# A change to a kernel

A Trainium2 kernel in raw Bass. Each change is traced through the code before it is run; then its result is given, and at the end why.

## The inputs

From the reference program:

~~~python
D_MODEL = 1024
BATCH = 1
SEQ = 256
DEPTH = 2
HEAD_DIM = 64
ATT_WIDTH = D_MODEL // 2
ATT_HEADS = ATT_WIDTH // HEAD_DIM
SG_WIDTH = D_MODEL // 4
SG_GROUPS = 4
SG_GROUP_DIM = SG_WIDTH // SG_GROUPS
CONV_WIDTH = D_MODEL // 4
MIX_WIDTH = ATT_WIDTH + SG_WIDTH + CONV_WIDTH
Q_OFF = 0
K_OFF = Q_OFF + ATT_WIDTH
V_OFF = K_OFF + ATT_WIDTH
SGU_OFF = V_OFF + ATT_WIDTH
SGV_OFF = SGU_OFF + SG_WIDTH
CA_OFF = SGV_OFF + SG_WIDTH
CG_OFF = CA_OFF + CONV_WIDTH
IN_COLS = CG_OFF + CONV_WIDTH
MOBA_BLOCK = 256
MOBA_TOPK = 3
Q_CHUNK = 128
SG_CHUNK = 128
CONV_TAPS = 31
ROPE_THETA = 10000.0
N_EXPERTS = 16
N_EXPERT_GROUPS = 4
EXPERTS_PER_GROUP = N_EXPERTS // N_EXPERT_GROUPS
TOP_K = 2
D_EXPERT = D_MODEL // 2
LN_EPS = 1e-5
NEG = -1e30
DEEPNORM_ALPHA = (2.0 * DEPTH) ** 0.25
DEEPNORM_BETA = (8.0 * DEPTH) ** -0.25
kernel_name = "hymba_moba_gmlp_conformer_grouped_moe"
_drawn_inputs = setup_inputs
def setup_inputs(seed: int = 0) -> dict:
    key = jax.random.key(seed)
    ks = jax.random.split(key, 24)
    f32 = jnp.float32
    nrm = lambda k, shape, sc: jax.random.normal(k, shape, f32) * sc
    gain = lambda k, shape: 1.0 + 0.02 * jax.random.normal(k, shape, f32)
    return {
        "x": jax.random.normal(ks[0], (BATCH, SEQ, D_MODEL), f32),
        "ln_in_g": gain(ks[1], (D_MODEL,)),
        "ln_in_b": nrm(ks[2], (D_MODEL,), 0.02),
        "w_in": nrm(ks[3], (DEPTH, D_MODEL, IN_COLS), D_MODEL ** -0.5),
        "w_out": nrm(ks[4], (DEPTH, MIX_WIDTH, D_MODEL), MIX_WIDTH ** -0.5 * DEEPNORM_BETA),
        "sg_ln_g": gain(ks[5], (DEPTH, SG_WIDTH)),
        "sg_ln_b": nrm(ks[6], (DEPTH, SG_WIDTH), 0.02),
        "sg_w": nrm(ks[7], (DEPTH, SG_GROUPS, SG_CHUNK, SG_CHUNK), SG_CHUNK ** -0.5),
        "sg_b": gain(ks[8], (DEPTH, SG_GROUPS, SG_CHUNK)),
        "conv_w": nrm(ks[9], (DEPTH, CONV_TAPS, CONV_WIDTH), CONV_TAPS ** -0.5),
        "conv_b": nrm(ks[10], (DEPTH, CONV_WIDTH), 0.02),
        "conv_ln_g": gain(ks[11], (DEPTH, CONV_WIDTH)),
        "conv_ln_b": nrm(ks[12], (DEPTH, CONV_WIDTH), 0.02),
        "ln_mix_g": gain(ks[13], (DEPTH, D_MODEL)),
        "ln_mix_b": nrm(ks[14], (DEPTH, D_MODEL), 0.02),
        "w_router": nrm(ks[15], (D_MODEL, N_EXPERTS), D_MODEL ** -0.5),
        "router_bias": nrm(ks[16], (N_EXPERTS,), 0.01),
        "w_gate": nrm(ks[17], (DEPTH, N_EXPERTS, D_MODEL, D_EXPERT), D_MODEL ** -0.5),
        "w_up": nrm(ks[18], (DEPTH, N_EXPERTS, D_MODEL, D_EXPERT), D_MODEL ** -0.5),
        "w_down": nrm(ks[19], (DEPTH, N_EXPERTS, D_EXPERT, D_MODEL), D_EXPERT ** -0.5 * DEEPNORM_BETA),
        "ln_ffn_g": gain(ks[20], (DEPTH, D_MODEL)),
        "ln_ffn_b": nrm(ks[21], (DEPTH, D_MODEL), 0.02),
    }
def setup_inputs(seed=0):
    import zlib
    import numpy as np
    out = dict(_drawn_inputs(seed))
    spreads = {}
    factors = {'sg_ln_g': 14.596,
     'sg_ln_b': 17.202,
     'sg_b': 4.627,
     'conv_b': 3.012,
     'conv_ln_g': 4.413,
     'conv_ln_b': 8.0}
    for name, (base, spread) in spreads.items():
        noise = np.random.default_rng([zlib.crc32(name.encode()), seed]).standard_normal(out[name].shape)
        drawn = base * np.exp(spread * noise) if base else spread * noise
        out[name] = __import__('jax').numpy.asarray(drawn.astype(out[name].dtype))
    for name, factor in factors.items():
        out[name] = (out[name] * factor).astype(out[name].dtype)
    return out
~~~

## The kernel

This version passes the check below. Parts that the changes do not touch are left out, as marked.

~~~python
import math
from contextlib import ExitStack
import numpy as np
import concourse.bass as bass
from concourse import mybir
ALU = mybir.AluOpType
ACT = mybir.ActivationFunctionType
AX_X = mybir.AxisListType.X
AX_XY = mybir.AxisListType.XY
F32 = mybir.dt.float32
BF16 = mybir.dt.bfloat16
I32 = mybir.dt.int32
F32R = mybir.dt.float32r
P = 128
SEQ = 256
TB = SEQ // P
D = 1024
KC = D // P
DEPTH = 2
HD = 64
HEADS = 8
ATT = HEADS * HD
SG = 256
GROUPS = 4
CV = 256
CB = CV // P
TAPS = 31
PAD = TAPS - 1
EXPERTS = 16
EGROUPS = 4
PER_GROUP = EXPERTS // EGROUPS
DE = 512
FC = DE // P
PAIRS = EXPERTS // 2
SLOTS = 64
ROUNDS = SEQ // SLOTS
EPS = 1e-5
NEG = -1e30
ALPHA = (2.0 * DEPTH) ** 0.25
SCALE = HD ** -0.5
BANK = 512
STRIP = 32
UNIT = 4096
RING = 8
SLABS = 5 + 2
PAIR_UNITS = 6
LAYER_UNITS = SLABS + PAIR_UNITS * PAIRS
WHOLE = (1, 2, 3, 4, 5, 6)
SLAB_COLS = [2048, 0, 512, 1536, 1024]
GROUP = 4
TURNS = GROUP * PAIR_UNITS // RING
ITERS = PAIRS // GROUP
assert GROUP * PAIR_UNITS % RING == 0
KEEP_START, KEEP_MIX, KEEP_ROUTER, KEEP_SLOTS = 18, 6, 18, 6
TR_ACT, TR_DVE = 2 * TB, 2 * TB
T_COS, T_SIN, T_IOTA, T_TIE, T_ID, T_FOLD, T_BEFORE, T_MASK = 0, 64, 128, 192, 208, 336, 352, 480
T_COLS = T_MASK + 256
# ... lines 58 to 64 stand in the diff
    t = np.zeros((P, T_COLS), np.float32)
    half = HD // 2
    inv = (10000.0 ** (-np.arange(half, dtype=np.float64) / half)).astype(np.float32)
    ang = np.arange(SEQ, dtype=np.float32)[:, None] * inv[None, :]
    for b in range(TB):
        t[:, T_COS + b * half:T_COS + (b + 1) * half] = np.cos(ang[b * P:(b + 1) * P].astype(np.float64))
        t[:, T_SIN + b * half:T_SIN + (b + 1) * half] = np.sin(ang[b * P:(b + 1) * P].astype(np.float64))
    t[:, T_IOTA:T_IOTA + SLOTS] = 1 + np.arange(SLOTS)
    t[:, T_TIE:T_TIE + 16] = (np.arange(4)[None, :] < np.arange(4)[:, None]).reshape(-1)
    r = np.arange(P)
    t[:, T_ID:T_ID + P] = r[:, None] == r[None, :]
    t[:, T_FOLD:T_FOLD + EXPERTS] = r[:, None] % STRIP == np.arange(EXPERTS)[None, :]
    t[:, T_BEFORE:T_BEFORE + P] = r[:, None] < r[None, :]
    t[:, T_MASK + P:T_MASK + 2 * P] = np.where(r[None, :] > r[:, None], np.float32(NEG), np.float32(0))
    return t
def trunk(nc, x, ln_in_g, ln_in_b, w_in, w_out, sg_ln_g, sg_ln_b, sg_w, sg_b, conv_w, conv_b,
          conv_ln_g, conv_ln_b, ln_mix_g, ln_mix_b, w_router, router_bias, w_gate, w_up, w_down,
          ln_ffn_g, ln_ffn_b, table, out):
    with ExitStack() as ctx:
        def sb(name, shape, dt=F32):
            return ctx.enter_context(nc.sbuf_tensor(name, [P] + shape, dt))
        def sem(name):
            return ctx.enter_context(nc.semaphore(name))
        bank = [ctx.enter_context(nc.psum_tensor(f"bank{i}", [P, BANK], F32)) for i in range(8)]
        ring = sb("ring", [RING, UNIT])
        ring_at = nc.sbuf_base - 4 * RING * UNIT
        h = sb("h", [TB, D])
        acc = h
        mix = sb("mix", [TB, D])
        mix_at = nc.sbuf_base - 4 * TB * D
        normal = mix
        xT_area = sb("xT_area", [KC * SEQ])
        xT = xT_area[:, :].rearrange("p (c t) -> p c t", c=KC)
        xT_at = nc.sbuf_base - 4 * KC * SEQ
        area_a = sb("area_a", [3072])
        area_a_at = nc.sbuf_base - 4 * 3072
        area_b = sb("area_b", [3072])
        area_b_at = nc.sbuf_base - 4 * 3072
        uv = sb("uv", [TB, 2 * SG])
        uv_at = nc.sbuf_base - 4 * TB * 2 * SG
        piece_area = sb("piece_area", [2 * TB * D - TB * 2 * SG])
        v_rows = mix[:, :, 0:ATT]
        glu = sb("glu", [CB, PAD + SEQ])
        conv = mix[:, 0, 0:CB * SEQ].rearrange("p (c t) -> p c t", c=CB)
        ln_par = sb("ln_par", [2, D])
# ... lines 110 to 123 left out
        mask_bf = sb("mask_bf", [2 * P], BF16)
        half_neg = sb("half_neg", [1])
        stats = sb("stats", [TB, 2, 6])
        mv = sb("mv", [TB, 2])
        n_ln = TB + DEPTH * LN_TILES
        var_eps = sb("var_eps", [n_ln])
        rstd = sb("rstd", [n_ln])
        row_max = sb("row_max", [TB, HEADS])
        neg_max = sb("neg_max", [TB, HEADS])
        row_sum = sb("row_sum", [TB, HEADS])
        row_inv = sb("row_inv", [TB, HEADS])
        gsum = sb("gsum", [3, TB * EGROUPS])
        mask_row = sb("mask_row", [TB, EXPERTS], BF16)
        wsum = sb("wsum", [2, TB])
        fullest = sb("fullest", [DEPTH], I32)
        slot = sb("slot", [TB, EXPERTS])
        gate = sb("gate", [TB, EXPERTS])
        slot_gate = sb("slot_gate", [2])
        qk_rows = area_a[:, 0:2048].rearrange("p (b n) -> p b n", b=TB)
        prob0 = area_a[:, 0:1024].rearrange("p (h k) -> p h k", h=HEADS)
        prob1 = area_a[:, 1024:3072].rearrange("p (h k) -> p h k", h=HEADS)
        part_logits = area_a[:, 2560:2816].rearrange("p (b t) -> p b t", b=TB)
        conv_sig = area_a[:, 2048:2560].rearrange("p (c t) -> p c t", c=CB)
        by_cos = [area_b[:, i * 1024:i * 1024 + 512] for i in range(2)]
        by_sin = [area_b[:, i * 1024 + 512:i * 1024 + 1024] for i in range(2)]
        qkT = area_b[:, 0:2048].rearrange("p (i c t) -> p i c t", i=2, c=HEADS // 2)
        probT = area_b[:, :].rearrange("p (g n) -> p g n", g=6)
        pick_w = area_b[:, 0:256].rearrange("p (b s) -> p b s", b=TB)
        silu = area_b[:, 512:1024]
        hid = area_b[:, 1024:1536]
        hidT = area_b[:, 1536:2048].rearrange("p (c s) -> p c s", c=FC)
        unread = area_b[:, 2464:2720]
        sgw_rows = area_a[:, 0:1024].rearrange("p (n s) -> p n s", n=DEPTH * GROUPS)
        taps_rows = area_a[0:DEPTH * TAPS + DEPTH, 1024:1280]
        sgb_rows = area_a[0:DEPTH * GROUPS, 1280:1408]
        orders = area_b[:, 0:3 * P]
        cmp = area_b[:, 2048:2048 + 2 * TB * EXPERTS * PER_GROUP].rearrange("p (i n) -> p i n", i=2)
        rt_e, score, biased, rank, sel = (
            area_b[:, 2304 + 32 * i:2336 + 32 * i].rearrange("p (b e) -> p b e", b=TB) for i in range(5))
        x_hi = nc.alloc_sbuf_tensor_at("x_hi", [P, KC, SEQ], F32R, offset=xT_at)
        x_lo = nc.alloc_sbuf_tensor_at("x_lo", [P, KC, SEQ], F32R, offset=area_b_at)
        w_split = [nc.alloc_sbuf_tensor_at(f"w_split{i}", [P, 2, BANK], F32R,
                                           offset=area_a_at + i * 4096 if i < 3 else area_b_at + 8192)
                   for i in range(SPLITS)]
        xi_hi = nc.alloc_sbuf_tensor_at("xi_hi", [P, KC, SEQ], F32R, offset=uv_at)
# ... lines 169 to 175 stand in the diff
        back = nc.alloc_sbuf_tensor_at("back", [P, TB, P], F32R, offset=area_b_at + 1024)
        n_hi = nc.alloc_sbuf_tensor_at("n_hi", [P, TB, D], F32R, offset=uv_at)
        n_lo = nc.alloc_sbuf_tensor_at("n_lo", [P, TB, D], F32R, offset=uv_at + 4 * TB * D)
        y_hi = nc.alloc_sbuf_tensor_at("y_hi", [P, D], F32R, offset=mix_at)
        y_lo = nc.alloc_sbuf_tensor_at("y_lo", [P, D], F32R, offset=mix_at + 4 * D)
        ident = tab[:, T_ID:T_ID + P]
        iota = tab[:, T_IOTA:T_IOTA + SLOTS]
        fold = tab[:, T_FOLD:T_FOLD + EXPERTS]
        tie = tab[:, T_TIE:T_TIE + 16].rearrange("p (i j) -> p i j", i=4)
        x_in = [sem(f"x_in{b}") for b in range(TB)]
        table_in = sem("table_in")
        setup_in = sem("setup_in")
        small_in = sem("small_in")
        par_in = sem("par_in")
        col_par_in = sem("col_par_in")
        out_done = sem("out_done")
        landed = [sem(f"landed{i}") for i in range(RING)]
        first_half_in = sem("first_half_in")
        used = sem("used")
        casts = sem("casts")
        pool_const = sem("pool_const")
        sgw_masked = sem("sgw_masked")
        setup_pe = sem("setup_pe")
        setup_copied = sem("setup_copied")
        norm_ready = sem("norm_ready")
        h_ready = sem("h_ready")
        result_ready = sem("result_ready")
        ln_var = sem("ln_var")
        ln_rstd = sem("ln_rstd")
        tr_pe = sem("tr_pe")
        tr_act = sem("tr_act")
        tr_dve = sem("tr_dve")
        sig_ready = sem("sig_ready")
        gain_step = sem("gain_step")
        gelu_ready = sem("gelu_ready")
        sgv_ready = sem("sgv_ready")
        conv_step = sem("conv_step")
        glu_ready = sem("glu_ready")
        convT_pe = sem("convT_pe")
        spatial_pe = sem("spatial_pe")
        conv_ln_done = sem("conv_ln_done")
        conv_out = sem("conv_out")
        sg_out = sem("sg_out")
        rot_products = sem("rot_products")
        rot_done = sem("rot_done")
        v0_pe = sem("v0_pe")
        v_ready = sem("v_ready")
# ... lines 223 to 257 left out
        class Pass:
            def __init__(self, name, used_sem, landed_sems, unit0, used0, pair0, rounds):
# ... lines 260 to 265 left out
                self.used = used_sem
# ... lines 267 to 273 left out
        for l in range(DEPTH):
            m = Pass("main", used, landed, l * LAYER_UNITS + SLABS, l * LAYER_UNITS + SLABS, l * PAIRS, 1)
            m.s = main_sems
            more_used = sem(f"more{l}_used")
            more_landed = [sem(f"more{l}_landed{i}") for i in range(RING)]
            o = Pass("more", more_used, more_landed, l * LAYER_UNITS + SLABS, RING, 0, ROUNDS - 1)
            o.s = moe_sems(f"more{l}")
            passes.append((m, o))
        def unit_at(n):
            return ring[:, n % RING, :]
        def wait_unit(pe, n):
            pe.wait_ge(landed[n % RING], 16 * (n // RING + 1))
# ... lines 286 to 289 left out
        def _(sp):
# ... lines 291 to 313 left out
            def load_slab(l, i, n):
                if n >= RING:
                    sp.wait_ge(used, n - RING + 1)
# ... lines 317 to 326 left out
                else:
                    sp.dma_start(dst, src).then_inc(landed[n % RING], 16)
            def load_pairs(l, ps, pairs, rnd, it):
                for j in range(pairs):
                    first = it * (2 * GROUP) + 2 * j
                    for u in range(PAIR_UNITS):
                        k = PAIR_UNITS * j + u
                        turn = rnd * (ITERS * GROUP * PAIR_UNITS) + it * (GROUP * PAIR_UNITS)
                        sp.wait_ge(ps.used, turn + (ps.used0 + k - RING + 1))
                        at = (ps.unit0 + k) % RING
# ... lines 337 to 352 left out
            for l in range(DEPTH):
                main, more = passes[l]
                for i in range(SLABS):
                    load_slab(l, i, l * LAYER_UNITS + i)
# ... lines 357 to 367 left out
                with sp.If(n > SLOTS):
                    sp.wait_ge(used, (l + 1) * LAYER_UNITS)
                    sp.sem_inc(more.used, RING)
# ... lines 371 to 373 left out
                    sp.wait_ge(more.used, RING + (ROUNDS - 1) * PAIRS * PAIR_UNITS)
# ... lines 375 to 379 left out
        def _(pe):
# ... lines 381 to 397 left out
            def turn(src, b):
                for half in range(2):
                    dst = bank[2 * b + half]
                    for c in range(4):
                        mm = pe.transpose(dst[:, c * P:(c + 1) * P], src[:, b, 4 * half + c::KC], ident)
                    mm.then_inc(tr_pe, 1)
            def shift_strips():
                for n in range(DEPTH):
                    for c in range(KC):
                        q = c % 4 * STRIP
                        mm = pe.matmul(bank[5][q:q + STRIP, n:n + 1], w_rt[:, c, :], col_par[:, 2 * n + 1, 1, c:c + 1],
                                       start=c < 4, stop=c >= 4)
                mm.then_inc(shift_pe, 1)
            def wait_xT(l, stage, b):
                pe.wait_ge(tr_act, TR_ACT * l + TB * (stage // 2) + b + 1)
                pe.wait_ge(tr_dve, TR_DVE * l + TB * (stage // 2) + b + 1)
            def block_slab(n, b, dst):
                wait_unit(pe, n)
                w = unit_at(n).rearrange("p (c n) -> p c n", c=KC)
                for c in range(KC):
                    mm = pe.matmul(dst[:, :], xT[:, c, b * P:(b + 1) * P], w[:, c, :],
                                   start=c == 0, stop=c == KC - 1)
                if b == TB - 1:
                    mm.then_inc(used, 1)
                return mm
            def product(l, i, b):
                n, k0 = i // KC, i % KC
                if k0 % 4 == 0:
                    pe.wait_ge(x_lo_ready, 2 * TB * l + TB * (k0 // 4) + b + 1)
                pe.wait_ge(w_lo_ready, 2 * KC * l + i + 1)
                w = w_split[i % SPLITS]
                for k, (x, part) in enumerate(((x_hi, 0), (x_hi, 1), (x_lo, 0))):
                    mm = pe.matmul(bank[4 + 2 * b + n][:, :], x[:, k0, b * P:(b + 1) * P], w[:, part, :],
                                   start=k0 == 0 and k == 0, stop=k0 == KC - 1 and k == 2)
                    if k0 == KC - 1 and b == 0 and k == 0:
                        mm.then_inc(used, 1)
                if b == TB - 1:
                    mm.then_inc(chunk_used, 1)
                return mm
            def in_product(l, i, b):
                n, c = i // KC, i % KC
                if i == 0:
                    pe.wait_ge(xi_hi_ready, TB * l + b + 1)
                    pe.wait_ge(xi_lo_ready, TB * l + b + 1)
                if b == 0:
# ... lines 443 to 457 stand in the diff
                groups_before = rnd * ITERS + it
                def nth(name, j, k=1, per=1):
                    pe.wait_ge(s[name], pairs_before * per + ((ps.pair0 + j) * per + k))
                def nth_group(name, g, k, per):
                    pe.wait_ge(s[name], groups_before * per + ((ps.pair0 // GROUP + g) * per + k))
                def landed_unit(k):
                    at = (ps.unit0 + k) % RING
                    turns = rnd * (ITERS * TURNS * 16) + it * (TURNS * 16)
                    pe.wait_ge(ps.landed[at], turns + 16 * ((ps.load0 + k) // RING + 1))
                    return ring[:, at, :]
                def gather(g, chunks):
                    for c in chunks:
                        if c >= 2:
                            nth_group("xe", g, c - 1, KC)
                        elif c == 0 and g:
                            nth("back", GROUP * g - 1)
                            nth("slot_gate", GROUP * g - 1)
                        for b in range(TB):
                            if c == 0:
                                nth_group("pick", g, b + 1, TB)
                            for part in (n_hi, n_lo):
                                mm = pe.matmul(bank[c % 2][:, :], part[:, b, c::KC], pick[:, b, :],
                                               start=b == 0 and part is n_hi, stop=b == TB - 1 and part is n_lo)
                        mm.then_inc(s["gathered"], 1)
                def turn_pick(j):
                    nth("pick_w", j)
                    for b in range(TB):
                        mm = pe.transpose(bank[j % 2][:, b * P:(b + 1) * P], pick_w[:, b, :], ident)
                    mm.then_inc(s["pick_t"], 1)
                def gate_up(j):
                    g, at = j // GROUP, (j % GROUP) * P
                    if ps.main and j in WHOLE:
                        for m in range(2):
                            w = [landed_unit(PAIR_UNITS * j + 2 * m + e) for e in range(2)]
                            for k in range(KC):
                                if j % GROUP == 0 and m == 0:
                                    if k == 4:
                                        gather(g, range(4, KC))
                                    nth_group("xe", g, k + 1, KC)
                                for e in range(2):
                                    mm = pe.matmul(bank[2 + m][e * SLOTS:(e + 1) * SLOTS, :],
                                                   xe[:, k, at + e * SLOTS:at + (e + 1) * SLOTS],
                                                   w[e][:, k * DE:(k + 1) * DE], start=k == 0, stop=k == KC - 1)
                                    if k == KC - 1:
                                        mm.then_inc(ps.used, 1)
                        return
                    for u in range(4):
# ... lines 505 to 515 left out
                        mm.then_inc(ps.used, 1)
# ... lines 517 to 521 left out
                def down(j):
                    nth("hidT", j)
                    if ps.main and j in WHOLE:
                        w = [landed_unit(PAIR_UNITS * j + 4 + e) for e in range(2)]
                        for n in range(2):
                            for k in range(FC):
                                for e in range(2):
# ... lines 529 to 532 left out
                                    if n and k == FC - 1:
                                        mm.then_inc(ps.used, 1)
# ... lines 535 to 537 left out
                    for u in range(2):
# ... lines 539 to 549 left out
                        mm.then_inc(ps.used, 1)
                def combine(j, parts):
                    for k in parts:
# ... lines 553 to 559 left out
                        elif j:
# ... lines 561 to 563 left out
                                           start=part is y_hi, stop=part is y_lo)
                        mm.then_inc(s["comb"], 1)
                fullest_here = None
                gather(0, range(0, 4))
                for j in range(pairs):
                    if ps.main and j == pairs - 1:
                        pe.wait_ge(routed, l + 1)
                        fullest_here = pe.value_load(fullest[0:1, l:l + 1], min_val=0, max_val=SEQ)
                    gate_up(j)
                    if j == 0:
                        turn_pick(0)
                        turn_hid(0)
                    else:
                        combine(j - 1, (0, 1))
                        turn_hid(j)
                        combine(j - 1, (2, 3))
                        turn_pick(j)
                    down(j)
                    if (j + 1) % GROUP == 0 and j + 1 < pairs:
                        gather((j + 1) // GROUP, range(0, 4))
                combine(pairs - 1, range(4))
                return fullest_here
            pe.wait_ge(pool_const, 4)
            keep_clock(5, KEEP_START)
            pe.wait_ge(table_in, 16)
            for l in range(DEPTH):
                u0 = l * LAYER_UNITS
                for b in range(TB):
                    pe.wait_ge(norm_ready, 2 * TB * l + b + 1)
                    turn(normal, b)
                wait_xT(l, 0, TB - 1)
                w = unit_at(u0).rearrange("p (c n) -> p c n", c=KC)
                for k in (2, 3, 0, 1):
                    if l == 0 and k == 2:
                        pe.wait_ge(first_half_in, 16)
                    elif k == (2, 0)[l == 0]:
                        wait_unit(pe, u0)
                    for c in range(KC):
                        mm = pe.matmul(bank[4 + k // 2][:, (k % 2) * SEQ:(k % 2 + 1) * SEQ],
                                       w[:, c, k * P:(k + 1) * P], xT[:, c, :], start=c == 0, stop=c == KC - 1)
                mm.then_inc(used, 1)
                if l == 0:
                    setup()
                for i in range(IN_CHUNKS):
                    if l == 0 and i == KC:
# ... lines 609 to 622 stand in the diff
                        for hp in range(HEADS // 2):
                            mm = pe.transpose(bank[2 * i + b][:, hp * P:(hp + 1) * P],
                                              qk_rows[:, b, i * ATT + hp * P:i * ATT + (hp + 1) * P], ident)
                        mm.then_inc(qkT_pe, 1)
                pe.wait_ge(gelu_ready, TB * (l + 1))
                pe.wait_ge(qkT_act, 4 * l + 2)
                for par in range(2):
                    pe.matmul(bank[6 + par][:, :], ident_bf[:, :],
                              mask_bf[:, P:2 * P].unsqueeze(1).to_broadcast([P, 4, P]), start=True, stop=False,
                              skip_group_check=True)
                for hp in range(HEADS // 2):
                    for par in range(2):
                        q = slice(par * HD, (par + 1) * HD)
                        mm = pe.matmul(bank[6 + par][:, hp * P:(hp + 1) * P], qkT[q, 0, hp, 0:P], qkT[q, 1, hp, 0:P],
                                       start=False, stop=True, skip_group_check=True)
                        if hp == HEADS // 2 - 1:
                            mm.then_inc(scores_pe, 1)
                pe.wait_ge(qkT_act, 4 * (l + 1))
                for i in range(4):
                    pe.matmul(bank[i][:, :], ident_bf[:, :],
                              mask_bf[:, :].unsqueeze(1).to_broadcast([P, 2, 2 * P]), start=True, stop=False,
                              skip_group_check=True)
                for hp in range(HEADS // 2):
                    for par in range(2):
                        q = slice(par * HD, (par + 1) * HD)
                        mm = pe.matmul(bank[2 * (hp // 2) + par][:, (hp % 2) * SEQ:(hp % 2 + 1) * SEQ],
                                       qkT[q, 0, hp, P:2 * P], qkT[q, 1, hp, :],
                                       start=False, stop=True, skip_group_check=True)
                        if hp % 2 == 1:
                            mm.then_inc(scores_pe, 1)
                pe.wait_ge(conv_ln_done, TB * (l + 1))
                pe.wait_ge(v_ready, TB * l + 1)
                pe.wait_ge(sgv_ready, TB * (l + 1))
                mixed = bank[4][:, :].rearrange("p (b n) -> p b n", b=TB)
                for g in range(GROUPS):
                    mm = pe.matmul(mixed[:, :, g * HD:(g + 1) * HD], sgwT[:, l, g, :],
                                   uv[:, :, SG + g * HD:SG + (g + 1) * HD], start=True, stop=True)
                mm.then_inc(spatial_pe, 1)
                block_slab(u0 + 4, 1, bank[5])
                for g in range(6):
                    pe.wait_ge(prob_ready, 3 * l + g // 2 + 1)
                    for i in range(4):
                        src = prob0[:, 4 * g + i, :] if g < 2 else prob1[:, 2 * g - 4 + i // 2, (i % 2) * P:(i % 2 + 1) * P]
                        mm = pe.transpose(bank[(g + 6) % 8][:, i * P:(i + 1) * P], src, ident)
                    mm.then_inc(probT_pe, 1)
# ... lines 668 to 740 left out
        def _(act):
# ... lines 742 to 760 left out
            def in_w_high(l, i):
                n = l * LAYER_UNITS + 1 + i // KC
                if i % KC == 0:
                    act.wait_ge(landed[n % RING], 16 * (n // RING + 1))
                if i >= IN_SPLITS:
                    act.wait_ge(in_chunk_used, IN_CHUNKS * l + i - IN_SPLITS + 1)
                act.activation(in_hi[i % IN_SPLITS][:, :], unit_at(n)[:, i % KC * BANK:(i % KC + 1) * BANK], ACT.Copy)\
                   .then_inc(in_hi_ready, 1)
            def w_high(l, i):
                n = l * LAYER_UNITS + 5 + i // KC
                if i % KC == 0:
                    act.wait_ge(landed[n % RING], 16 * (n // RING + 1))
# ... lines 773 to 795 left out
            def experts(l, ps, pairs, rnd, it):
# ... lines 797 to 805 left out
                        act.activation(xe[:, c, :], bank[c % 2][:, :], ACT.Identity,
                                       scale=col_par[:, 2 * l + 1, 0, c:c + 1], bias=col_par[:, 2 * l + 1, 1, c:c + 1])\
                           .then_inc(s["xe"], 1)
                for j in range(pairs):
                    if j % GROUP == 0:
                        tokens(j // GROUP)
                    act.wait_ge(ps.used, units_before + (ps.used0 + PAIR_UNITS * j + (2 if ps.main and j in WHOLE else 3)))
                    act.activation(silu, bank[2][:, :], ACT.Silu).then_inc(s["silu"], 1)
                    nth("pick_t", j)
                    act.activation(unread, bank[j % 2][:, 0:SEQ], ACT.Copy, accum_out=slot_gate[:, j % 2:j % 2 + 1])\
                       .then_inc(s["slot_gate"], 1)
                    nth("slot_gate", j)
                    if ps.main and j == 0:
                        act.wait_ge(h_ready, 2 * TB * (l + 1))
                    for n in range(2):
                        if n == 0:
                            nth("down_half", j)
                        else:
                            act.wait_ge(ps.used, units_before + (ps.used0 + PAIR_UNITS * (j + 1)))
                        act.activation(y_hi[:, n * BANK:(n + 1) * BANK], bank[5 + n][:, :], ACT.Copy,
                                       scale=slot_gate[:, j % 2:j % 2 + 1]).then_inc(s["y_hi"], 1)
            act.preload_act_table(ACT.Identity)
            act.wait_ge(col_par_in, 16 * 6)
            for l in range(DEPTH):
                scaled_columns(3 * l, 2 * l, [(0, 0), (1, 0)])
                in_x_high(l)
                for i in range(IN_SPLITS):
                    in_w_high(l, i)
                act.wait_ge(used, l * LAYER_UNITS + 1)
                act.activation(conv_sig, bank[5][:, :].rearrange("p (c t) -> p c t", c=CB), ACT.Sigmoid)\
                   .then_inc(sig_ready, 1)
                if l == 0:
                    act.wait_ge(setup_pe, DEPTH + 1)
                    nt = DEPTH * TAPS + DEPTH
                    act.activation(tapsT[:, :, :], bank[3][:, 0:CB * nt].rearrange("p (c k) -> p c k", c=CB), ACT.Copy)\
                       .then_inc(taps_copied, 1)
                    act.activation(sgbT[:, :], bank[3][:, 256:256 + DEPTH * GROUPS], ACT.Copy)
                    for n in range(DEPTH):
                        ins = act.activation(sgwT[:, n, :, :], bank[6 + n][:, :].rearrange("p (g t) -> p g t", g=GROUPS),
                                             ACT.Copy)
                    ins.then_inc(setup_copied, 1)
                for i in range(IN_SPLITS, IN_CHUNKS):
                    in_w_high(l, i)
                next_params(ln_mix_g[l], ln_mix_b[l], 2 * TB * l + TB)
                act.wait_ge(used, l * LAYER_UNITS + 4)
                for b in range(TB):
                    act.activation(uv[:, b, :], bank[6 + b][:, :], ACT.Gelu_apprx_tanh).then_inc(gelu_ready, 1)
                act.wait_ge(v0_pe, l + 1)
                act.activation(v_rows[:, 0, :], bank[5][:, :], ACT.Copy).then_inc(v_ready, 1)
                for b in range(TB):
                    for i in range(2):
                        act.wait_ge(qkT_pe, 4 * l + 2 * b + i + 1)
                        act.activation(qkT[:, i, :, b * P:(b + 1) * P],
                                       bank[2 * i + b][:, :].rearrange("p (c t) -> p c t", c=4), ACT.Copy)\
                           .then_inc(qkT_act, 1)
                act.wait_ge(conv_ln_done, TB * (l + 1))
                act.activation(mix[:, :, ATT + SG:D], mix[:, :, ATT + SG:D], ACT.Silu).then_inc(conv_out, 1)
                for qb in range(TB):
                    act.wait_ge(max_ready, TB * l + qb + 1)
                    for hd in range(HEADS):
                        if qb == 0:
                            src, dst = bank[6 + hd % 2][:, (hd // 2) * P:(hd // 2 + 1) * P], prob0[:, hd, :]
                        else:
                            src = bank[2 * (hd // 4) + hd % 2][:, (hd // 2 % 2) * SEQ:(hd // 2 % 2 + 1) * SEQ]
                            dst = prob1[:, hd, :]
                        act.activation(dst, src, ACT.Exp, bias=neg_max[:, qb, hd:hd + 1], scale=SCALE,
                                       accum_out=row_sum[:, qb, hd:hd + 1]).then_inc(exp_done, 1)
                act.wait_ge(used, l * LAYER_UNITS + 5)
                act.activation(v_rows[:, 1, :], bank[5][:, :], ACT.Copy).then_inc(v_ready, 1)
                for g in (1, 3, 5):
                    act.wait_ge(probT_pe, 6 * l + g + 1)
                    act.activation(probT[:, g, :], bank[(g + 6) % 8][:, :], ACT.Copy).then_inc(probT_act, 1)
                act.wait_ge(probT_pe, 6 * (l + 1))
                for i in range(SPLITS - 1):
                    w_high(l, i)
                x_high(l)
                act.wait_ge(tr_pe, 4 * (3 * l + 2))
                for i in range(SPLITS - 1, 2 * KC):
                    w_high(l, i)
                normal_high(l, 0)
                half_turned(l, 0)
                if l == 0:
                    act.wait_ge(shift_pe, 1)
                    act.activation(shift_logits[:, :], bank[5][:, 0:DEPTH], ACT.Copy).then_inc(shift_copied, 1)
                    act.wait_ge(shift_copied, 1)
                strips_out(l, 0)
                normal_high(l, 1)
                half_turned(l, 1)
                strips_out(l, 1)
                act.wait_ge(router_pe, l + 1)
                act.activation(rt_e[:, :, :], bank[5][:, 64:64 + TB * EXPERTS].rearrange("p (b e) -> p b e", b=TB),
                               ACT.Exp, scale=-1.0).then_inc(router_exp, 1)
                main, more = passes[l]
                experts(l, main, PAIRS, 0, 0)
                act.wait_ge(routed, l + 1)
                n = act.value_load(fullest[0:1, l:l + 1], min_val=0, max_val=SEQ)
# ... lines 902 to 968 left out
        def _(dve):
# ... lines 970 to 1022 left out
            def in_w_low(l, i):
                dve.wait_ge(in_hi_ready, IN_CHUNKS * l + i + 1)
                at, cols = (l * LAYER_UNITS + 1 + i // KC) % RING, slice(i % KC * BANK, (i % KC + 1) * BANK)
                dve.tensor_tensor(in_lo[at][:, cols], ring[:, at, cols], in_hi[i % IN_SPLITS][:, :].bitcast(F32),
                                  ALU.subtract).then_inc(in_lo_ready, 1)
            def w_low(l, i):
                dve.wait_ge(w_hi_ready, 2 * KC * l + i + 1)
                w, c = w_split[i % SPLITS], OUT_CHUNKS[i % KC]
                dve.tensor_tensor(w[:, 1, :], unit_at(l * LAYER_UNITS + 5 + i // KC)[:, c * BANK:(c + 1) * BANK],
# ... lines 1032 to 1112 left out
            def experts(l, ps, pairs, rnd, it):
# ... lines 1114 to 1151 left out
                for j in range(pairs):
                    nth("silu", j)
                    dve.wait_ge(ps.used, units_before + (ps.used0 + PAIR_UNITS * j + 4))
# ... lines 1155 to 1168 left out
                            picks((j + 1) // GROUP)
                        weighted_picks(j + 1)
                    for n in range(2):
                        nth("y_hi", j, n + 1, 2)
                        half = slice(n * BANK, (n + 1) * BANK)
                        dve.scalar_tensor_tensor(out=y_lo[:, half], in0=bank[5 + n][:, :],
                                                 scalar=slot_gate[:, j % 2:j % 2 + 1], in1=y_hi[:, half].bitcast(F32),
                                                 op0=ALU.mult, op1=ALU.subtract).then_inc(s["y_lo"], 1)
                for parts in ((0, 1), (2, 3)):
                    add_back(pairs - 1, parts)
                    sum_stats(pairs - 1, parts)
                dve.wait_ge(s["stats"], 4 * (rnd * ITERS + it + (l + 1 if ps.main else 1)))
                return fullest_here
            x_norm = []
            for b in range(TB):
                dve.wait_ge(x_in[b], 16)
                x_norm.append(norm_stats(h[:, b, :], b, D))
            for b in range(TB):
                norm_center(x_norm[b], h[:, b, :], b)
            dve.wait_ge(col_par_in, 16 * 6)
            for l in range(DEPTH):
                scaled_columns(3 * l, 2 * l)
                in_x_low(l)
                for i in range(IN_SPLITS):
                    in_w_low(l, i)
                if l == 0:
                    dve.wait_ge(pool_const, 4)
                dve.wait_ge(sig_ready, l + 1)
                dve.tensor_tensor(glu[:, :, PAD:PAD + SEQ], bank[4][:, :].rearrange("p (c t) -> p c t", c=CB),
                                  conv_sig, ALU.mult).then_inc(glu_ready, 1)
                dve.wait_ge(glu_ready, l + 1)
                dve.wait_ge(h_ready, 2 * TB * l + TB)
                if l == 0:
                    dve.wait_ge(taps_copied, 1)
                for k in range(TAPS):
                    for cb in range(CB):
                        n = CB * k + cb
                        tap = tapsT[:, cb, l * TAPS + k:l * TAPS + k + 1]
                        src = glu[:, cb, k:k + SEQ]
                        if k == 0:
                            ins = dve.tensor_scalar(conv[:, cb, :], src, tap,
                                                    tapsT[:, cb, DEPTH * TAPS + l:DEPTH * TAPS + l + 1], ALU.mult, ALU.add)
                        else:
                            dve.wait_ge(conv_step, CB * TAPS * l + n - 1)
# ... lines 1213 to 1227 stand in the diff
                layer_norms(lambda b: bank[4][:, b * CV:(b + 1) * CV], lambda b: mix[:, b, ATT + SG:D],
                            cv_ln[:, l, 0, :], cv_ln[:, l, 1, :], CV, conv_ln_done)
                dve.wait_ge(gelu_ready, TB * (l + 1))
                layer_norms(lambda b: uv[:, b, SG:2 * SG], lambda b: uv[:, b, SG:2 * SG],
                            sg_ln[:, l, 0, :], sg_ln[:, l, 1, :], SG, sgv_ready)
                for qb in range(TB):
                    for i in range((2, 4)[qb]):
                        dve.wait_ge(scores_pe, 6 * l + 2 * qb + i + 1)
                        if qb == 0:
                            src = bank[6 + i][:, :].rearrange("p (h k) -> p h k", h=4)
                            dst = row_max[:, 0, i::2]
                        else:
                            src = bank[i][:, :].rearrange("p (h k) -> p h k", h=2)
                            dst = row_max[:, 1, 4 * (i // 2) + i % 2:4 * (i // 2) + i % 2 + 3:2]
                        ins = dve.tensor_reduce(dst, src, AX_X, ALU.max)
                    step(ins)
                    dve.tensor_scalar(neg_max[:, qb, :], row_max[:, qb, :], -SCALE, None, ALU.mult).then_inc(max_ready, 1)
                over_sums(l, 0, 0, HEADS)
                dve.wait_ge(spatial_pe, l + 1)
                for b in range(TB):
                    for g in range(GROUPS):
                        ins = dve.scalar_tensor_tensor(
                            out=mix[:, b, ATT + g * HD:ATT + (g + 1) * HD],
                            in0=bank[4][:, b * SG + g * HD:b * SG + (g + 1) * HD],
                            scalar=sgbT[:, l * GROUPS + g:l * GROUPS + g + 1],
                            in1=uv[:, b, g * HD:(g + 1) * HD], op0=ALU.add, op1=ALU.mult)
                ins.then_inc(sg_out, 1)
                over_sums(l, 1, 0, HEADS // 2)
                over_sums(l, 1, HEADS // 2, HEADS)
                for g in (0, 2, 4):
                    dve.wait_ge(probT_pe, 6 * l + g + 1)
                    dve.tensor_copy(probT[:, g, :], bank[(g + 6) % 8][:, :]).then_inc(probT_dve, 1)
                for i in range(SPLITS - 1):
                    w_low(l, i)
                x_low(l)
                for i in range(SPLITS - 1, 2 * KC):
                    w_low(l, i)
                    if i in (KC + 2, KC + 4):
                        dve.wait_ge(chunk_used, 2 * KC * l + KC)
                        residual(l, (i - KC - 2) // 2, 0)
                for b in range(TB):
                    if b == 0:
                        dve.wait_ge(proj_pe, l + 1)
                    else:
# ... lines 1272 to 1316 left out
~~~

## The check

Each version is built for the chip and then run in the instruction-level simulator with its race detector on. The run must end, and the outputs must be finite and agree with the reference within bounds. A version can fail by a data race, a semaphore race, a deadlock, NaN or inf, wrong values, a read of memory that it has not written, or a refusal by the build. The simulator fills memory that was never written with NaN and refuses most reads of bytes that still belong to an earlier tile.

## Change 1, to the kernel above

~~~diff
--- before.py
+++ after.py
@@ -58,7 +58,9 @@
 OUT_CHUNKS = [4, 5, 6, 7, 0, 1, 2, 3]
 SPLITS = 4
 IN_SPLITS = 7
-IN_CHUNKS = 2 * KC
+IN_SLABS = 3
+IN_CHUNKS = IN_SLABS * KC
+IN_BANKS = ((0, 1), (2, 3), (6, 7))
 LN_TILES = 4 * TB
 COL_NORMS = 2 * DEPTH
 def constants():
@@ -169,7 +171,7 @@
         xi_lo = nc.alloc_sbuf_tensor_at("xi_lo", [P, KC, SEQ], F32R, offset=area_b_at + 4096)
         in_hi_at = [uv_at + 8192 + 2048 * i for i in range(4)] + [area_b_at + 2048, area_a_at + 6144, area_a_at + 10240]
         in_hi = [nc.alloc_sbuf_tensor_at(f"in_hi{i}", [P, BANK], F32R, offset=at) for i, at in enumerate(in_hi_at)]
-        in_slots = sorted({(l * LAYER_UNITS + 1 + n) % RING for l in range(DEPTH) for n in range(2)})
+        in_slots = sorted({(l * LAYER_UNITS + 1 + n) % RING for l in range(DEPTH) for n in range(IN_SLABS)})
         in_lo = {at: nc.alloc_sbuf_tensor_at(f"in_lo{at}", [P, UNIT], F32R, offset=ring_at + 4 * UNIT * at) for at in in_slots}
         xe = nc.alloc_sbuf_tensor_at("xe", [P, KC, GROUP * P], F32, offset=xT_at)
         pick = nc.alloc_sbuf_tensor_at("pick", [P, TB, GROUP * P], F32R, offset=area_a_at + 8192)
@@ -443,15 +445,12 @@
                     pe.wait_ge(in_lo_ready, IN_CHUNKS * l + i + 1)
                 w_hi, w_lo = in_hi[i % IN_SPLITS][:, :], in_lo[(l * LAYER_UNITS + 1 + n) % RING][:, c * BANK:(c + 1) * BANK]
                 for k, (x, w) in enumerate(((xi_hi, w_hi), (xi_lo, w_hi), (xi_hi, w_lo))):
-                    mm = pe.matmul(bank[2 * n + b][:, :], x[:, c, b * P:(b + 1) * P], w,
+                    mm = pe.matmul(bank[IN_BANKS[n][b]][:, :], x[:, c, b * P:(b + 1) * P], w,
                                    start=c == 0 and k == 0, stop=c == KC - 1 and k == 2)
                     if b == TB - 1 and k == 1:
                         mm.then_inc(in_chunk_used, 1)
                 if b == TB - 1 and c == KC - 1:
                     mm.then_inc(used, 1)
-            def rows_slab(n, banks):
-                for b in range(TB):
-                    block_slab(n, b, bank[banks[b]])
             def experts(l, ps, pairs, rnd, it):
                 s = ps.s
                 pairs_before = rnd * PAIRS + it * GROUP
@@ -609,14 +608,13 @@
                         pe.wait_ge(setup_copied, 1)
                     for b in range(TB):
                         in_product(l, i, b)
-                rows_slab(u0 + 3, (6, 7))
+                block_slab(u0 + 4, 0, bank[5]).then_inc(v0_pe, 1)
                 pe.wait_ge(conv_step, CB * TAPS * (l + 1))
                 for b in range(TB):
                     for cb in range(CB):
                         mm = pe.transpose(bank[4][:, b * CV + cb * P:b * CV + (cb + 1) * P],
                                           conv[:, cb, b * P:(b + 1) * P], ident)
                 mm.then_inc(convT_pe, 1)
-                block_slab(u0 + 4, 0, bank[5]).then_inc(v0_pe, 1)
                 pe.wait_ge(rot_done, 2 * TB * (l + 1))
                 for b in range(TB):
                     for i in range(2):
@@ -1213,15 +1211,18 @@
                             ins = dve.scalar_tensor_tensor(out=conv[:, cb, :], in0=src, scalar=tap,
                                                            in1=conv[:, cb, :], op0=ALU.mult, op1=ALU.add)
                         ins.then_inc(conv_step, 1)
-                    if k % 2 == 1 and IN_SPLITS + k // 2 < IN_CHUNKS:
-                        in_w_low(l, IN_SPLITS + k // 2)
+                    if k < 2 * (2 * KC - IN_SPLITS):
+                        if k % 2 == 1:
+                            in_w_low(l, IN_SPLITS + k // 2)
+                    elif k + IN_SPLITS - 2 * KC + IN_SPLITS < IN_CHUNKS:
+                        in_w_low(l, k + IN_SPLITS - 2 * KC + IN_SPLITS)
                 if l == 0:
                     dve.wait_ge(small_in, 16 * 7)
                     dve.tensor_copy(before_bf[:, :], orders[:, 0:P]).then_inc(casts, 1)
                     dve.tensor_copy(ident_bf[:, :], ident).then_inc(casts, 1)
                     dve.tensor_copy(mask_bf[:, :], orders[:, P:3 * P]).then_inc(casts, 1)
                     dve.wait_ge(casts, 3)
-                dve.wait_ge(used, l * LAYER_UNITS + 3)
+                dve.wait_ge(used, l * LAYER_UNITS + 1 + IN_SLABS)
                 rotary_products(l, 0)
                 rotary_products(l, 1)
                 dve.wait_ge(convT_pe, l + 1)
~~~

### Trace

1. The diff, in order.
 - Constants: `IN_SLABS = 3`, so `IN_CHUNKS` goes from 16 to 24; `IN_BANKS` maps slab n, block b to banks (0,1), (2,3), (6,7).
 - `in_slots` now ranges over three slabs, giving more `in_lo` aliases on ring slots.
 - `in_product` writes `bank[IN_BANKS[n][b]]`; `rows_slab` is removed.
 - PE: `rows_slab(u0 + 3, (6, 7))` goes, and `block_slab(u0 + 4, 0, bank[5]).then_inc(v0_pe, 1)` moves ahead of the `conv_step` wait and the conv transposes into bank 4.
 - DVE: the tap loop interleaves `in_w_low` on a new schedule.
 - DVE: the wait before `rotary_products` becomes `used >= l * LAYER_UNITS + 4`.

2. Does the DVE schedule cover every chunk once? Before the taps, i = 0..6. The first branch holds for k < 2*(16-7) = 18. There k=1 gives 7, k=3 gives 8 and k=17 gives 15. After that i = k - 2: k=18 gives 16, k=22 gives 20, k=25 gives 23, and k=26 would give 24, which is refused. All of 0..23 appear in order. Taps k=26..30 remain after the last split.

3. Do the counters match? `in_chunk_used`, `in_hi_ready` and `in_lo_ready` each rise by one per chunk, 24 per layer, and every printed wait uses `IN_CHUNKS * l`. At i=23, ACT waits for `in_chunk_used >= 24l + 17`, which is chunk 16's last high read, the previous occupant of `in_hi[2]`. `used` gets 1 from slab 0, then 2, 3, 4 from the three split slabs at c=7, and 5 from `block_slab(u0 + 4, 1, ...)`. ACT's GELU wait of `l * 55 + 4` still means slab 3 is complete. The counts agree.

4. Ring slots: layer 0 uses units 1, 2, 3 in slots 1, 2, 3. Layer 1 uses units 56, 57, 58 in slots 0, 1, 2. `in_slots` is therefore [0, 1, 2, 3], and every lookup `in_lo[at]` exists. In-place writing of slot 3 follows `in_hi_ready` for that chunk, and ACT's high split followed `landed`. The slot is released by `used` only on the k=2 product, which reads the low part. SP cannot refill it early.

5. Could a cycle arise? Chunk 7's high part needs chunk 0 consumed. Chunks 0..6 are split before the taps on both engines, and PE consumes them without needing `conv_step`. At k=1 DVE asks for chunk 7, which ACT produces once chunk 0 is used. At k=25 chunk 23 needs chunk 16 used, and chunk 16's low part was made at k=18. PE waits on nothing later than that. No cycle is visible in the printed lines; part of the ACT work before it, such as `next_params`, comes after all 24 high splits.

6. Are banks 6 and 7 free for slab 3? In layer 0, ACT reads `bank[6 + n]` for `sgwT` before `setup_copied`, and PE waits for `setup_copied` at i=8. Slab 3 begins at i=16. In layer 1 the position is still after the slab 2 products, as `rows_slab` was. This closes.

7. Lifetimes of the split operands: `xi_hi` at `uv_at` covers 8192 bytes, including all of `uv`. GELU writes `uv` only after `used` reaches 4, hence after the last read of `xi_hi`. `xi_lo` covers `area_b` bytes 4096 to 12288, and `in_hi[4]` covers bytes 2048 to 4096, both under `by_cos` and `by_sin`. The raised rotary wait orders those writes after slab 3. `orders` ends at byte 1536 of `area_b`, clear of both. `in_hi[5]` occupies `area_a` 6144 to 8192, under `qk_rows`, which the rotation fills only after the products. `conv_sig` occupies 8192 to 10240, clear of `in_hi[6]` at 10240. These close.

8. Is bank 5 free at the earlier `block_slab`? ACT reads it for `conv_sig`. Formerly `conv_step` gave that order. Now DVE waits for `sig_ready` before the taps, and `in_lo_ready` for i=7 comes from DVE after that wait. PE waits for that increment before chunk 7, so the bank 5 write is ordered. This closes as well.

9. Who waits for `v0_pe`, and what does it free? ACT runs `act.wait_ge(v0_pe, l + 1)` and then writes `v_rows[:, 0, :]`. The declarations are `v_rows = mix[:, :, 0:ATT]` and `conv = mix[:, 0, 0:CB * SEQ]`, with ATT = 512 and CB * SEQ = 512. So `v_rows[:, 0, :]` and `conv` are the same 2048 bytes per partition. Question: what keeps ACT's copy behind the last use of `conv`?

10. Before the change PE waited for `conv_step >= 62 * (l + 1)`, issued four transposes reading `conv`, then the V product with `v0_pe`. The Trainium skill's TensorE page says matmuls start and complete in program order, so `v0_pe` also proved the transposes done. After the change `v0_pe` comes from a product that precedes both the wait and the transposes. In layer 0 it needs chunk 23 (made on DVE after tap k=25) and unit 4 landed, nothing more. DVE still has taps k=26..30, each reading and writing `conv[:, cb, :]`, ten instructions.

11. Do ACT's other waits cover it? Before the write it has, among others, `in_chunk_used`, `used >= 55l + 4`, whatever `next_params` awaits from its argument `2 * TB * l + TB`, and `v0_pe`. The GELU instructions add nothing about `conv`. `conv_ln_done` is awaited only after the V copy and the `qkT` copies. Neither `conv_step` nor `convT_pe` is on the printed path. The body of `next_params` is left out, but it was given an LN-stage count that layer 0 meets early, not a conv count.

12. So ACT's write is unordered with DVE's late taps and always unordered with PE's transposes of `conv[:, cb, 0:P]` and `conv[:, cb, P:2P]`. Even on a schedule where the taps win, no semaphore links the transposes to the ACT write. The effect on values would be V rows inside the conv branch, or conv values inside V, but the unordered access itself comes first.

13. Forecast: splits, counts, slots and banks hold. The moved `v0_pe` drops the only order between the last uses of `conv` (DVE's late taps and PE's transposes) and the V copy into the same bytes of `mix`. A race detector should report this in layer 0, ahead of any comparison of outputs.

Verdict before the run: it fails with a data race (chance of passing: 4 in 100).

### Result

The version failed with a data race.

~~~text
RaceCondition: Single-core race (core 0)
WRITE(mix) without proper synchronization with prior op READ(mix) which is PE instruction #230, but this WRITE is only synchronized with PE instructions through #229.
Prior Instruction I-952 :  PE Matmult wait:S[conv_step]>=62 out=[dt.float32@bank4_set:[[512, 128], [1, 128]]] in=[dt.float32@tab_set+208:[[352, 128], [1, 128]], dt.float32@mix_set:[[2048, 128], [1, 128]]] start_tensor_calc=True stop_tensor_calc=True is_transpose=True tile_size=(128, 128) tile_position=(0, 0) 
Current Instruction I-4399 : ACT Activation wait:S[v0_pe]>=1 out=[dt.float32@mix_set:[[2048, 128], [1, 512]]] in=[dt.float32@bank5_set:[[512, 128], [1, 512]], 0, 1, 0] func=ActivationFunctionType.Copy  update:S[v_ready]++1
~~~

## Trying a fix

Steps 9 to 12 found this fault. `I-952` is the first PE transpose of `conv` (`conv_step` >= 62, layer 0); `I-4399` is ACT's copy to `v_rows[:, 0, :]`, ordered only through PE #229 by `v0_pe`. Required: ACT must also wait for `convT_pe`, which leaves the early V product in place.

~~~diff
--- before.py
+++ after.py
@@ -850,4 +850,5 @@
                     act.activation(uv[:, b, :], bank[6 + b][:, :], ACT.Gelu_apprx_tanh).then_inc(gelu_ready, 1)
                 act.wait_ge(v0_pe, l + 1)
+                act.wait_ge(convT_pe, l + 1)
                 act.activation(v_rows[:, 0, :], bank[5][:, :], ACT.Copy).then_inc(v_ready, 1)
                 for b in range(TB):
~~~

The fourth transpose raises `convT_pe` once per layer, after PE has waited for all 62 conv steps, so the wait covers both the PE reads and the DVE taps on these bytes. No cycle appears: ACT has made all 24 high parts by then, and the transposes do not need `v_ready`. The same line serves layer 1. The remaining risk is a second fault in left-out lines or among the new third-slab lifetimes, which looks small. Chance of passing: 90 in 100.

The patched version passed the check.

The pass confirms that `act.wait_ge(convT_pe, l + 1)` cures the fault; the patched version was not run on a chip. The early V product and the third split slab stay. What is given up is an early V copy on ACT: it again follows the transposes of `conv`. Raising `v0_pe` on the first PE transpose that follows those of `conv` instead, with the V product left early, would be another place for the same order; no run tested that.

## Why change 1 failed

A write must be ordered after every earlier use of its bytes, and where that use is on another engine a semaphore has to carry the order, directly or through other waits. Before the change, the V product stood behind the transposes on PE, so `v0_pe` proved them done. A chip would be exposed too: the Trainium skill's overview calls unsynchronized concurrent access to the same memory a real hazard. Actual corruption was not run.

The trace in hindsight. The forecast was right, and by the real cause. Steps 9 and 10 decided it: the shared bytes, and `v0_pe` raised before the transposes. Both hold on a recount.

Step 11 rested in part on a guess about the left-out body of `next_params`. The message settles it for the reported pair of PE and ACT. It does not name the unordered taps of steps 10 and 12. No wait in the printed code orders them before the copy, though the body of `next_params` is left out; the patched version orders them through `convT_pe`. Its pass also shows no cycle in the simulator, in line with step 5.

To carry over. When a product whose increment another engine awaits is moved ahead of other instructions on an in-order engine, list what that increment used to prove finished, and check whether the waiter, or work ordered behind it, overwrites bytes, under any alias, that those instructions read or wrote, or reads bytes that they wrote, with no other wait to give the order.
